# A change to a kernel

A Trainium2 kernel in Tile. Each change is traced through the code before it is run; then its result is given, and at the end why.

## The inputs

From the reference program:

~~~python
D_MODEL = 1024
BATCH = 1
SEQ = 2048
DEPTH = 1
MIX_WIDTH = D_MODEL
HG_WIDTH = MIX_WIDTH // 2
HG_HEAD_DIM = 128
HG_HEADS = HG_WIDTH // HG_HEAD_DIM
HG_CHUNK = 64
RW_WIDTH = MIX_WIDTH - HG_WIDTH
RW_HEAD_DIM = 64
RW_HEADS = RW_WIDTH // RW_HEAD_DIM
RW_DECAY_LORA = 64
RW_AAA_LORA = 64
RW_GATE_LORA = 128
RW_COLS = 3 * RW_WIDTH + RW_DECAY_LORA + RW_AAA_LORA + RW_GATE_LORA
HG_COLS = 4 * HG_WIDTH
IN_COLS = HG_COLS + RW_COLS
D_FF = 2816
CONV_WIDTH = 3
NORM_EPS = 1e-6
RW_GN_EPS = 64e-5
L2_EPS = 1e-12
kernel_name = "hybrid_hgrn2_rwkv7_convffn"
_drawn_inputs = setup_inputs
def setup_inputs(seed: int = 0) -> dict:
    key = jax.random.key(seed)
    ks = jax.random.split(key, 24)
    f32 = jnp.float32
    nrm = lambda k, s: jax.random.normal(k, s, f32)
    L = DEPTH
    return {
        "x": nrm(ks[0], (BATCH, SEQ, D_MODEL)),
        "norm1_w": 1.0 + 0.02 * nrm(ks[1], (L, D_MODEL)),
        "w_in": nrm(ks[2], (L, D_MODEL, IN_COLS)) * D_MODEL ** -0.5,
        "hg_lb_logits": 0.1 * nrm(ks[3], (L + 1, HG_WIDTH)),
        "hg_norm_w": 1.0 + 0.02 * nrm(ks[4], (L, HG_WIDTH)),
        "rw_shift_mu": jax.random.uniform(ks[5], (L, RW_COLS), f32),
        "rw_w0": jax.random.uniform(ks[6], (L, RW_WIDTH), f32, -6.5, -1.5),
        "rw_w2": 0.1 * nrm(ks[7], (L, RW_DECAY_LORA, RW_WIDTH)) * RW_DECAY_LORA ** -0.5,
        "rw_a0": 0.1 * nrm(ks[8], (L, RW_WIDTH)),
        "rw_a2": 0.1 * nrm(ks[9], (L, RW_AAA_LORA, RW_WIDTH)) * RW_AAA_LORA ** -0.5,
        "rw_g2": nrm(ks[10], (L, RW_GATE_LORA, RW_WIDTH)) * RW_GATE_LORA ** -0.5,
        "rw_k_k": 0.85 + 0.02 * nrm(ks[11], (L, RW_WIDTH)),
        "rw_k_a": 1.0 + 0.02 * nrm(ks[12], (L, RW_WIDTH)),
        "rw_r_k": 0.1 * nrm(ks[13], (L, RW_WIDTH)),
        "rw_ln_w": 1.0 + 0.02 * nrm(ks[14], (L, RW_WIDTH)),
        "rw_ln_b": 0.02 * nrm(ks[15], (L, RW_WIDTH)),
        "w_out": nrm(ks[16], (L, MIX_WIDTH, D_MODEL)) * MIX_WIDTH ** -0.5,
        "norm2_w": 1.0 + 0.02 * nrm(ks[17], (L, D_MODEL)),
        "w_up": nrm(ks[18], (L, D_MODEL, 2 * D_FF)) * D_MODEL ** -0.5,
        "conv_w": nrm(ks[19], (L, CONV_WIDTH, 2 * D_FF)) * CONV_WIDTH ** -0.5,
        "conv_b": 0.02 * nrm(ks[20], (L, 2 * D_FF)),
        "w_down": nrm(ks[21], (L, D_FF, D_MODEL)) * D_FF ** -0.5,
        "final_norm_w": 1.0 + 0.02 * nrm(ks[22], (D_MODEL,)),
    }
def setup_inputs(seed=0):
    import zlib
    import numpy as np
    out = dict(_drawn_inputs(seed))
    spreads = {}
    factors = {'norm1_w': 2.872,
     'hg_lb_logits': 8.0,
     'hg_norm_w': 28.146,
     'rw_w2': 36.64,
     'rw_a0': 3.903,
     'rw_a2': 3.794,
     'rw_k_k': 200.0,
     'rw_k_a': 7.288,
     'rw_ln_w': 200.0,
     'rw_ln_b': 200.0,
     'norm2_w': 13.934,
     'conv_b': 13.709,
     'final_norm_w': 22.571}
    for name, (base, spread) in spreads.items():
        noise = np.random.default_rng([zlib.crc32(name.encode()), seed]).standard_normal(out[name].shape)
        drawn = base * np.exp(spread * noise) if base else spread * noise
        out[name] = __import__('jax').numpy.asarray(drawn.astype(out[name].dtype))
    for name, factor in factors.items():
        out[name] = (out[name] * factor).astype(out[name].dtype)
    return out
~~~

## The kernel

This version passes the check below. Parts that the changes do not touch are left out, as marked.

~~~python
from contextlib import ExitStack
import concourse.bass as bass
import concourse.tile as tile
from concourse import mybir
from concourse._compat import with_exitstack
F32 = mybir.dt.float32
F32R = mybir.dt.float32r
BF16 = mybir.dt.bfloat16
U32 = mybir.dt.uint32
AF = mybir.ActivationFunctionType
ALU = mybir.AluOpType
AX = mybir.AxisListType
PSUM = bass.MemoryType.PSUM
DRAM = bass.MemoryType.DRAM
NOSYNC = mybir.DependencyInfo(mybir.DependencyClass.NoSync, mybir.DependencyReason.DATA)
P = 128
T = 2048
D = 1024
KD = D // P
BLK = 512
NBLK = T // BLK
FF = 2816
NFF = FF // P
TICK = 2000.0
NEG_C = -0.6065306597126334
HG_SCALE = 128.0 ** -0.5
# ... lines 27 to 33 stand in the diff
    c = np.zeros((P, C_W), np.float32)
    p = np.arange(P)[:, None]
# ... lines 36 to 41 stand in the diff
    s = p % 64
    c[:, C_S1:C_S1 + 64] = t > s
    c[:, C_S1 + 64:C_S1 + 128] = t >= s
    c[:, C_DG:C_DG + 64] = t == s
    for l in range(6):
        m = 1 << l
        tq = np.arange(64).reshape(-1, 2, m)[:, 1, :].reshape(1, 32)
        c[:, C_LV + 64 * l:C_LV + 64 * l + 32] = ((tq // (2 * m)) == (s // (2 * m))) & ((s // m) % 2 == 0)
    c[:, C_SCAN:C_SCAN + 512] = (np.arange(512) % 64 != 0)[None, :]
    return c
@with_exitstack
def tile_layer(ctx, tc, consts, x, norm1_w, w_in, hg_lb_logits, hg_norm_w, rw_shift_mu, rw_w0, rw_w2,
               rw_a0, rw_a2, rw_g2, rw_k_k, rw_k_a, rw_r_k, rw_ln_w, rw_ln_b, w_out, norm2_w, w_up,
               conv_w, conv_b, w_down, final_norm_w, out, pairs=(0, 1, 2, 3), heads=(0, 1, 2, 3),
               stages=("1", "2"), dbg=None):
    nc = tc.nc
    V, S, TE = nc.vector, nc.scalar, nc.tensor
    dma, store = nc.sync.dma_start, nc.gpsimd.dma_start
    cp = ctx.enter_context(tc.tile_pool(name="cp", bufs=1, reuse_waits="tile"))
    dp = ctx.enter_context(tc.tile_pool(name="dp", bufs=1, space=DRAM))
    pools = {}
    cx = ctx.enter_context(ExitStack())
    xp_ = cx.enter_context(tc.tile_pool(name="xp", bufs=1, reuse_waits="tile"))
    def row_tile():
        return xp_.tile([P, 4, D], F32, tag="xt", name="xt", bufs=1)
    ident = cp.tile([P, P], F32, name="ident")
    cst = cp.tile([P, C_ID], F32, name="cst")
    dma(ident, consts[:, C_ID:C_ID + P])
    first = row_tile()
    for i in range(4):
        dma(first[:, i, :], x[0, i * P:(i + 1) * P, :])
    cen = cst[:, C_CEN:C_CEN + P]
    blk1 = cst[:, C_ONE:C_ONE + P]
    s1m = cst[:, C_S1:C_S1 + P]
    dgm = cst[:, C_DG:C_DG + 64]
    scanm = cst[:, C_SCAN:C_SCAN + 512]
    ones = cp.tile([P, P], F32, name="ones")
    V.memset(ones, 1.0)
    def pst(name):
        return pools["ps"].tile([P, 512], F32, tag="mm", name=name, bufs=8)
    def eps_tile(v, name):
        t_ = cp.tile([P, 1], F32, name=name)
        V.memset(t_, v)
        return t_
    eps6 = eps_tile(1e-6, "eps6")
    epsgn = eps_tile(64e-5, "epsgn")
    tables = {AF.Exp: "natural_log_exp_and_others", AF.Ln: "natural_log_exp_and_others",
              AF.Sigmoid: "sigmoid_and_others", AF.Tanh: "sigmoid_and_others", AF.Silu: "silu_and_others"}
    tab = {"now": None, "pre": None, "uses": []}
    def act(out_, in_, func, **kw):
        want = tables.get(func)
        if want is not None and want != tab["now"]:
            pre = S.preload_act_table_set(want)
            for u_ in tab["uses"]:
                tc.add_manual_dep(pre.ins, u_.ins.name, NOSYNC, reason="table order")
            tab.update(now=want, pre=pre, uses=[])
        i_ = S.activation(out_, in_, func, **kw)
        if want is not None:
            tc.add_manual_dep(i_.ins, tab["pre"].ins.name, NOSYNC, reason="table order")
            tab["uses"].append(i_)
        return i_
    def rstd(pool, xt, name, sqt="nsq", sqb=1):
        sq = pool.tile([P, D], BF16, tag=sqt, name="nsq", bufs=sqb)
        st = pool.tile([P, 2], F32, tag="nst", name=name, bufs=8)
        act(sq, xt, AF.Square, accum_out=st[:, 0:1])
        act(st[:, 1:2], st[:, 0:1], AF.Ln, bias=eps6, scale=1.0 / D)
        act(st[:, 1:2], st[:, 1:2], AF.Exp, scale=-0.5)
        return st[:, 1:2]
    vt = cp.tile([P, P], F32, name="vt")
    off = {}
    with tc.tile_pool(name="vp", bufs=1, reuse_waits="tile") as vp, tc.tile_pool(name="ps0", bufs=1, space=PSUM, reuse_waits="tile") as pools["ps"]:
        rows = vp.tile([P, P], F32, name="rows")
        V.memset(rows, 0.0)
        n = 0
        queues = [nc.gpsimd.dma_start, S.dma_start]
        for nm, a, k in (("n1", norm1_w, 8), ("n2", norm2_w, 8), ("hgn", hg_norm_w, 4), ("mu", rw_shift_mu, 14),
                         ("w0", rw_w0, 4), ("a0", rw_a0, 4), ("kk", rw_k_k, 4), ("ka", rw_k_a, 4),
                         ("rk", rw_r_k, 4), ("lnw", rw_ln_w, 4), ("lnb", rw_ln_b, 4)):
            queues[len(off) % 2](rows[n:n + k, :], a.rearrange("o (k p) -> (o k) p", p=P))
            off[nm] = n
# ... lines 122 to 127 left out
        TE.transpose(vps[:, :P], rows, ident)
        V.tensor_copy(vt, vps[:, :P])
    def vec(nm, i):
        return vt[:, off[nm] + i:off[nm] + i + 1]
# ... lines 132 to 147 left out
    oT = [dp.tile([D, BLK], F32, name=f"oT{b}") for b in range(NBLK)]
    x1d = [dp.tile([BLK, D], F32, name=f"x1d{b}") for b in range(NBLK)]
    h2d = [dp.tile([D, BLK], F32, name=f"h2d{b}") for b in range(NBLK)]
    gd_ = [dp.tile([FF, BLK], F32, name=f"gd{b}") for b in range(NBLK)]
# ... lines 152 to 154 left out
    Sg = [[dp.tile([KH * P, BLK], F32, name=f"Sg{g}{i}") for i in range(4)] for g in range(2)]
    Tw = [dp.tile([KH * P, BLK], F32, name=f"Tw{i}") for i in range(4)]
# ... lines 157 to 160 left out
    def g_sums(tile_, g, kk):
        a11, a12, a21, a22 = (tile_(krows(gd_[2 * g + u], q, kk)) for u in range(2) for q in range(2))
# ... lines 163 to 166 left out
        for i, t_ in enumerate((a22, a11, a21, a12)):
# ... lines 168 to 171 left out
    M2 = [dp.tile([P, BLK], F32, name=f"M2{i}") for i in range(4)]
    def d_loads(s_, tile_):
        g, p, kk = steps[s_]
        _, a, b = DP[p]
        return (tile_(krows(Sg[g][a], 0, kk) if isinstance(a, int) else krows(gd_[2 * g + a[0]], a[1], kk)),
                tile_(krows(Tw[b], 0, kk) if isinstance(b, int) else wd_quarter(*b, kk)))
# ... lines 178 to 181 left out
    Ts = [[dp.tile([BLK, BLK], F32, name=f"Ts{h}{i}") for i in range(4)] for h in range(2)]
# ... lines 183 to 203 left out
    def transposed(xt, nm, psum, evict):
        n = len(xt)
        for k in range(KD):
            tp = psum()
            for i in range(n):
                TE.transpose(tp[:, i * P:(i + 1) * P], xt[i][:, k * P:(k + 1) * P], ident)
            evict(k, tp[:, :n * P], vec(nm, k))
            yield 109 * n
    def mm3(acc, lhs, rhs, first, last, skip=False):
        (lh, ll), (rh, rl) = lhs, rhs
        TE.matmul(acc, lh, rh, start=first, stop=False, skip_group_check=skip)
        TE.matmul(acc, lh, rl, start=False, stop=False, skip_group_check=skip)
        TE.matmul(acc, ll, rh, start=False, stop=last, skip_group_check=skip)
    def phase1(c1):
        hp = c1.enter_context(tc.tile_pool(name="hp", bufs=1, reuse_waits="tile"))
        wp = c1.enter_context(tc.tile_pool(name="wp", bufs=2, reuse_waits="tile"))
        sp = c1.enter_context(tc.tile_pool(name="sp", bufs=1, reuse_waits="tile"))
        rp = c1.enter_context(tc.tile_pool(name="rp", bufs=1, reuse_waits="tile"))
# ... lines 222 to 230 left out
        TTs = hp.tile([P, 16, 64], F32, name="TTs")
        Af = hp.tile([P, 4, P], F32, name="Af")
        for t_ in (TTs, Af):
# ... lines 234 to 244 left out
        def shift_mix(acc, i, y):
            mu = vec("mu", i)
            act(y, acc, AF.Copy, scale=omu[:, i:i + 1])
# ... lines 248 to 286 left out
        def ev_v(nb, j):
            def f(acc):
                t_ = stg("hv", "hv", 2)
                act(t_, acc, AF.Copy)
# ... lines 291 to 304 left out
        def out_block(nb, oh=None, ol=None, then=None):
            for i2 in range(2):
                for dh in range(2):
                    accs = [bank("pj") for _ in range(2)]
                    for k in range(KD):
                        if i2 == 0 and dh == 0 and oh is None:
                            raw = stg("sg", "oraw", 2)
                            dma(raw, oT[nb][k * P:(k + 1) * P, :])
                            split_to(hh[:, k, :], hl[:, k, :], raw)
                        if i2 == 1 and dh == 0 and oh is not None:
                            raw = stg("sg", "oraw", 2)[:, 0:256]
                            dma(raw, oT[nb][k * P:(k + 1) * P, 256:512])
# ... lines 317 to 320 left out
                        if k == KD - 2:
# ... lines 322 to 324 left out
                            for q in range(2):
                                t0 = nb * BLK + (i2 * 2 + q) * P
                                dma(xh[q], x[0, t0:t0 + P, dh * 512:dh * 512 + 512])
# ... lines 328 to 335 left out
                    for q in range(2):
                        V.tensor_add(xh[q], accs[q], xh[q])
                        r0 = (i2 * 2 + q) * P
                        dma(x1d[nb][r0:r0 + P, dh * 512:dh * 512 + 512], xh[q])
        rows = {}
        def load4(key, src, r0):
            def f():
                rows[key] = row_tile()
                for i in range(4):
                    dma(rows[key][:, i, :], src[r0 + i * P:r0 + (i + 1) * P, :])
# ... lines 346 to 354 left out
        def turn(nb):
            t_ = rows[nb]
            for k in range(KD):
                tp = bank("pj")
                for i in range(4):
                    TE.transpose(tp[:, i * P:(i + 1) * P], t_[:, i, k * P:(k + 1) * P], ident)
                act(t_[:, :, k * P:(k + 1) * P], tp.rearrange("p (i t) -> p i t", i=4), AF.Copy)
                yield 436
        def split_h(nb, k):
            src, w = rows[nb][:, :, k * P:(k + 1) * P], vec("n1", k)
            h4, l4 = (t_[:, k, :].rearrange("p (i t) -> p i t", i=4) for t_ in (hh, hl))
            act(h4, src, AF.Copy, scale=w)
# ... lines 367 to 371 left out
        def sum_load(m):
            def f():
                rows[("S", m)] = [t_.rearrange("p (k t) -> p k t", k=2) for t_ in four_tiles(row_tile())]
                for i, t_ in enumerate(rows[("S", m)]):
                    dma(t_, hsrc(0, i // 2, i % 2, 2 * m, 2))
            return f
        def sum_make(m):
            def f():
                for i, t_ in enumerate(four_sums(*rows.pop(("S", m)))):
                    dma(tdst(0, i, 2 * m, 2), t_)
            return f
        def o_take(m):
            def f():
# ... lines 385 to 388 left out
                dma(t_, oT[2][2 * m * P:2 * (m + 1) * P, 0:256].rearrange("(k p) t -> p k t", p=P))
# ... lines 390 to 392 left out
        def to_h(k, tp, w):
            act(hh[:, k, :], tp, AF.Copy, scale=w)
            V.scalar_tensor_tensor(hl[:, k, :], tp, w, hh[:, k, :].bitcast(F32), ALU.mult, ALU.subtract)
        def to_h2(nb):
            def evict(k, tp, w):
                t_ = wp.tile([P, BLK], F32, tag="wraw", name="h2", bufs=4)
                act(t_, tp, AF.Copy, scale=w)
                dma(h2d[nb][k * P:(k + 1) * P, :], t_)
            return evict
        def constants():
            dma(w2a2[0:64, :], rw_w2[0])
            dma(w2a2[64:128, :], rw_a2[0])
            dma(cst, consts[:, 0:C_ID])
            dma(g2, rw_g2[0])
# ... lines 407 to 414 left out
        def dense():
# ... lines 416 to 439 left out
            for nb in range(NBLK):
                if nb + 1 < NBLK:
                    extra += [(at[nb] + 18, ("E", load4(nb + 1, x[0], (nb + 1) * BLK))),
                              (at[nb] + 22, ("E", norm4(nb + 1))), (at[nb] + 25, ("T", nb + 1))]
                if nb >= 2:
                    extra += [(at[nb] + 6, ("E", load4(("N", nb - 2), x1d[nb - 2], 0))),
                              (at[nb] + 10, ("E", norm4(("N", nb - 2)))), (at[nb] + 11, ("N", nb - 2))]
            for m in range(2):
                extra += [(at[3] + 14 + 5 * m, ("E", sum_load(m))), (at[3] + 17 + 5 * m, ("E", sum_make(m)))]
# ... lines 449 to 453 left out
            Win = [[[dp.tile([P, 4, P], F32, name=f"Win{ct}{k2}{c}") for c in "hl"] for k2 in range(2)]
# ... lines 455 to 474 left out
            for n, jb in enumerate(jobs):
                if jb[0] == "E":
# ... lines 477 to 520 left out
        def last_dma(nb):
            return nc.gpsimd.dma_start if nb == NBLK - 1 else dma
        er0 = lambda e: 64 if e == 0 else 0
        def quads():
            return [(b, h, e, u) for b in range(4) for h in range(2) for e in range(2) for u in U]
        def col0(u, e):
            return er0(e) if u == 0 else 64 - er0(e)
        c16 = lambda t_: t_.rearrange("p u (c t) -> p (u c) t", t=64)
        v16 = lambda t_: t_.rearrange("p u (b e t) -> p (u b) e t", e=2, t=64)
        U = range(2)
        def rw_super(nb, s_):
            tl = stage[("tl", nb)]
            r, k, v = (stage.pop(("rkv", nb, s_, w)) for w in range(3))
            prs = (2 * s_, 2 * s_ + 1)
            pc = [slice(p * P, (p + 1) * P) for p in prs]
            def tile_(tag, shape, name):
                return rp.tile([P] + shape, F32, tag=tag, name=name)
            def bank2():
                return ps.tile([P, 2, BLK], F32, tag="rw", name="rw", bufs=2)
            ai = tile_("KBT", [2, 2, BLK], "ai")
            a, iW = ai[:, 0], ai[:, 1]
            bs_ = [bank2() for _ in U]
            for u in U:
                TE.matmul(bs_[u][:, 0, :], w2a2[64:128, pc[u]], tl[64:128, :], start=True, stop=True)
                TE.matmul(bs_[u][:, 1, :], w2a2[0:64, pc[u]], tl[0:64, :], start=True, stop=True)
            for u in U:
                act(a[:, u], bs_[u][:, 0, :], AF.Sigmoid, bias=vec("a0", prs[u]))
                act(iW[:, u], bs_[u][:, 1, :], AF.Sigmoid, bias=vec("w0", prs[u]))
            yield
            mk_ = tile_("M", [4, 2, BLK], "mk")
            c, km, sq = mk_[:, 0], mk_[:, 1], mk_[:, 2]
            for u in U:
                V.tensor_tensor_scan(c[:, u], scanm, iW[:, u], 0.0, ALU.mult, ALU.add)
                act(sq[:, u], k[:, u], AF.Square, scale=vec("kk", prs[u]))
                act(km[:, u], a[:, u], AF.Identity, bias=oka[:, prs[u]:prs[u] + 1], scale=vec("ka", prs[u]))
            yield
            W = tile_("UV", [16, 65], "W")
            WC = tile_("WC", [16, 1], "WC")
            V.memset(W[:, :, 0:1], 1.0)
            act(W[:, :, 1:65], c16(c), AF.Exp, scale=NEG_C)
            act(iW, c, AF.Exp, scale=-NEG_C)
            b1 = bank2()
            for u in U:
                TE.matmul(b1[:, u, :], blk1, sq[:, u], start=True, stop=True)
            V.tensor_scalar_max(sq, b1, 1e-24)
            V.tensor_mul(km, km, k)
            yield
            act(sq, sq, AF.Ln)
            act(sq, sq, AF.Exp, scale=-0.5)
            V.tensor_copy(WC, W[:, :, 64:65])
            AR = tile_("AR", [2, 2, 8, 64], "AR")
            AT, RT = AR[:, :, 0], AR[:, :, 1]
            W4 = W.rearrange("p (u c) t -> p u c t", u=2)
            r4 = lambda t_: t_.rearrange("p u (c t) -> p u c t", t=64)
            V.tensor_mul(RT, r4(r), W4[:, :, :, 1:65])
            yield
            BV = tile_("BV", [2, BLK], "BV")
            b1 = bank2()
            for u in U:
                V.scalar_tensor_tensor(BV[:, u], km[:, u], vec("rk", prs[u]), r[:, u], ALU.mult, ALU.mult)
            for u in U:
                TE.matmul(b1[:, u, :], blk1, BV[:, u], start=True, stop=True)
            for u in U:
                V.scalar_tensor_tensor(c[:, u], k[:, u], vec("kk", prs[u]), sq[:, u], ALU.mult, ALU.mult)
            yield
            V.scalar_tensor_tensor(AT, r4(c), -1.0, W4[:, :, :, 0:64], ALU.mult, ALU.mult)
            KB = tile_("KB", [8, 4, 64], "KB")
            V.tensor_mul(KB[:, :, 0::3, :], v16(km), v16(iW))
            yield
            V.tensor_mul(a, a, iW)
            V.tensor_mul(KB[:, :, 1:3, :], v16(c), v16(a))
            V.tensor_mul(BV, b1, v)
            yield
            M = tile_("M", [2, 2, 4, 2, P], "M")
            for j in range(2):
                for u in U:
                    s1 = bank2()
                    for i in range(4):
                        b, e = 2 * j + i // 2, i % 2
                        for h in range(2):
                            hr = slice(h * 64, h * 64 + 64)
                            TE.matmul(s1[:, h, i * P:i * P + P], KB[hr, 4 * u + b, 2 * e:2 * e + 2, :],
                                      AR[hr, u, :, 2 * b + e, :], start=True, stop=True)
                    for h in range(2):
                        V.tensor_mul(M[:, :, u, 2 * j:2 * j + 2, h, :].rearrange("p e b t -> p b e t"),
                                     s1[:, h].rearrange("p (b e t) -> p b e t", e=2, t=P),
                                     s1m.unsqueeze(1).unsqueeze(1).broadcast_to([P, 2, 2, P]))
# ... lines 608 to 615 stand in the diff
                    m0 = (e * 2 + q) * 16
# ... lines 617 to 623 stand in the diff
                for i in range(8):
                    TE.transpose(tp[:, i // 4, (i % 4) * P:(i % 4 + 1) * P],
                                 KB[:, 4 * u + i // 2, (i % 2) * 2:(i % 2) * 2 + 2, :], ident)
                act(KBT[:, u], tp.rearrange("p j (c t) -> p (j c) t", t=P), AF.Copy)
            yield
            RHS = tile_("KB", [8, 2, P], "RHS")
            UV = tile_("UV", [8, 2, P], "UV")
            tp = bank2()
            for u in U:
                for b in range(4):
                    TE.transpose(tp[:, u, b * P:(b + 1) * P], AT[:, u, 2 * b:2 * b + 2, :], ident)
            tpv = tp.rearrange("p u (b h t) -> p (u b) h t", h=2, t=64)
            tq = bank2()
            for u in U:
                for b in range(4):
                    TE.matmul(tq[:, u, b * P:(b + 1) * P], v[:, u, b * P:(b + 1) * P], cen, start=True, stop=True)
            tqv = tq.rearrange("p u (b t) -> p (u b) t", t=P)
            act(UV[0:64, :, 0, :], tqv[0:64], AF.Copy)
            act(UV[64:128, :, 1, :], tqv[64:128], AF.Copy)
            act(RHS[64:128, :, :, 0:64], tpv[0:64], AF.Copy)
            act(RHS[0:64, :, :, 0:64], tpv[64:128], AF.Copy)
            done["rw1"] += 1
            yield
            lv = bank2()
            for b, h, e, u in quads():
                kr, c0, sl = 64 - er0(e), col0(u, e), (b * 2 + h) * 64
                TE.matmul(lv[c0:c0 + 64, u, sl:sl + 64], M[kr:kr + 64, e, u, b, h, 0:64],
                          UV[kr:kr + 64, 4 * u + b, e, h * 64:h * 64 + 64], start=True, stop=True,
                          tile_position=(kr, c0))
            lvv = lv.rearrange("p u (b h t) -> p u b h t", h=2, t=64)
            act(RHS[:, 0:4, :, 64:128], lvv[:, 0], AF.Copy)
            for e in range(2):
                r0, c0 = er0(e), col0(1, e)
                act(RHS[r0:r0 + 64, 4:8, :, 64:128], lvv[c0:c0 + 64, 1], AF.Copy)
            yield
# ... lines 659 to 665 stand in the diff
                tmp = rp.tile([P, 144], F32, tag="etmp", name="etmp")
                tv = tmp[:, 0:nr * ncol].rearrange("m (a b) -> m a b", b=ncol)
                V.tensor_mul(tv, E[:, j, j + 1:32].unsqueeze(2).broadcast_to([P, nr, ncol]),
                             Ti[:, j, 0:ncol].unsqueeze(1).broadcast_to([P, nr, ncol]))
# ... lines 670 to 690 stand in the diff
            for b, h, e, u in quads():
# ... lines 692 to 710 stand in the diff
                for e in range(2):
                    r0 = er0(e)
                    c0 = r0 + 32 * u
# ... lines 714 to 719 stand in the diff
                TE.matmul(qus[u][c0:c0 + 64, b // 2, sl:sl + P], TTs[r0:r0 + 64, u * 8 + b * 2 + h, :],
                          RHS[r0:r0 + 64, 4 * u + b, h, :], start=True, stop=True, tile_position=(r0, c0))
            quv = [qus[u].rearrange("p j (b h t) -> p (j b) h t", h=2, t=P) for u in U]
            act(M[:, 0, 0, :, :, 0:64], quv[0][:, :, :, 0:64], AF.Copy)
            for e in range(2):
                r0, c0 = er0(e), col0(1, e)
                act(M[r0:r0 + 64, 0, 1, :, :, 0:64], quv[1][c0:c0 + 64, :, :, 0:64], AF.Copy)
            for u in U:
                for e in range(2):
                    r0, c0 = er0(e), col0(u, e)
                    act(UV[r0:r0 + 64, 4 * u:4 * u + 4, e, :].rearrange("p b (h t) -> p b h t", t=64),
                        quv[u][c0:c0 + 64, :, :, 64:128], AF.Copy)
            yield
            for u in U:
                Q, G = M[:, 0, u, :, :, 0:64], M[:, 1, u, :, :, 0:64]
                yg = bank2()
                for w in range(2):
                    for b in range(4):
                        for e in range(2):
                            rs_ = slice(er0(e), er0(e) + 64)
                            sl = w * 256 + b * 64
                            for h in range(2):
                                rhs = (M[rs_, e, u, b, h, 64:128] if w == 0
                                       else KBT[rs_, u, 2 * b + e, h * 64:h * 64 + 64])
                                TE.matmul(yg[h * 64:h * 64 + 64, e, sl:sl + 64], Q[rs_, b, h, :], rhs,
                                          start=True, stop=True, tile_position=(er0(e), h * 64))
                ygv = yg.rearrange("p e (w b t) -> p w e b t", w=2, t=64)
                V.tensor_add(G.rearrange("p b e t -> p e b t"), ygv[:, 1],
                             dgm.unsqueeze(1).unsqueeze(1).broadcast_to([P, 2, 4, 64]))
                RTe = RT[:, u].rearrange("p (b e) t -> p e b t", e=2)
                V.tensor_add(RTe, ygv[:, 0], RTe)
            yield
            XH = tile_("XH", [2, 9, 64], "XH")
            V.tensor_copy(XH[:, :, 0, :], Xc[:, 2 * s_:2 * s_ + 2, :])
            xp, yp = bank2(), bank2()
            for u in U:
                for ch in range(8):
                    b, e = ch // 2, ch % 2
                    for h in range(2):
                        TE.matmul(xp[h * 64:h * 64 + 64, u, ch * 64:ch * 64 + 64], KBT[:, u, ch, h * 64:h * 64 + 64],
                                  UV[:, 4 * u + b, e, h * 64:h * 64 + 64], start=ch == 0, stop=False,
                                  tile_position=(0, h * 64), skip_group_check=True)
            for u in U:
                for ch in range(8):
                    b, e = ch // 2, ch % 2
                    for h in range(2):
                        TE.matmul(yp[h * 64:h * 64 + 64, u, ch * 64:ch * 64 + 64],
                                  UV[:, 4 * u + b, e, h * 64:h * 64 + 64], M[:, e, u, b, h, 64:128], start=ch == 0,
                                  stop=False, tile_position=(0, h * 64), skip_group_check=True)
            yield
            WC2 = WC.rearrange("p (u c) t -> p u c t", u=2)
            for ch in range(8):
                b, e = ch // 2, ch % 2
                cs_ = slice(ch * 64, ch * 64 + 64)
                for u in U:
                    for h in range(2):
                        hr = slice(h * 64, h * 64 + 64)
                        TE.matmul(xp[hr, u, cs_], M[hr, 1, u, b, e, 0:64], XH[hr, u, ch, :], start=False,
                                  stop=ch == 7, tile_position=(h * 64, h * 64), skip_group_check=True)
                V.tensor_mul(XH[:, :, ch + 1, :], xp[:, :, cs_], WC2[:, :, ch].broadcast_to([P, 2, 64]))
                yield
            V.tensor_copy(Xc[:, 2 * s_:2 * s_ + 2, :], XH[:, :, 8, :])
            for u in U:
                for ch in range(8):
                    cs_ = slice(ch * 64, ch * 64 + 64)
                    for h in range(2):
                        hr = slice(h * 64, h * 64 + 64)
                        TE.matmul(yp[hr, u, cs_], XH[hr, u, ch, :], RT[hr, u, ch, :], start=False, stop=ch == 7,
                                  tile_position=(h * 64, h * 64), skip_group_check=True)
            yo = tile_("KB", [2, 2, BLK], "yo")
            y1, y2 = yo[:, 0], yo[:, 1]
            act(y1, yp, AF.Square)
            yield
            b1 = bank2()
            for u in U:
                TE.matmul(b1[:, u, :], blk1, y1[:, u], start=True, stop=True)
            act(y1, b1, AF.Ln, bias=epsgn, scale=1.0 / 64)
            act(y1, y1, AF.Exp, scale=-0.5)
            V.tensor_mul(y2, yp, y1)
            for u in U:
# ... lines 800 to 805 left out
            for u in U:
                TE.matmul(gm[:, u, :], g2[:, pc[u]], gdt, start=True, stop=True)
# ... lines 808 to 812 left out
        def hg_unit(nb, j):
            q, f, v, gg = (stage.pop((n_, nb, j)) for n_ in "qfvg")
            k = rp.tile([P, BLK], F32, tag="hk", name="hk")
            V.tensor_scalar(k, f, -1.0, 1.0, ALU.mult, ALU.add)
            VT = rp.tile([P, 4, P], F32, tag="VT", name="VT")
            tp = bank("hg")
            for b in range(4):
                TE.transpose(tp[:, b * P:(b + 1) * P], v[:, b * P:(b + 1) * P], ident)
            act(VT, tp.rearrange("p (b t) -> p b t", t=P), AF.Copy)
            yield
            A = rp.tile([P, 4, 64], F32, tag="hA", name="A")
            Pf = f
            Sf = rp.tile([P, BLK], F32, tag="Sf", name="Sf")
            V.memset(Sf.rearrange("p (n e) -> p n e", e=2)[:, :, 1:2], 1.0)
            def scaled(l):
                m = 1 << l
                X = rp.tile([P, BLK], F32, tag="hX", name="hX", bufs=3)
# ... lines 830 to 832 left out
                if l == 0:
                    act(vw(X)[:, :, 0, :], vw(k)[:, :, 0, :], AF.Copy)
                    act(vw(Sf)[:, :, 0, :], vw(Pf)[:, :, 1, :], AF.Copy)
                else:
                    V.tensor_mul(vw(X)[:, :, 0, :], vw(k)[:, :, 0, :], vw(Sf)[:, :, 0, :])
                    V.tensor_mul(vw(Sf)[:, :, 0, :], vw(Sf)[:, :, 0, :],
                                 vw(Pf)[:, :, 1, m - 1:m].broadcast_to([P, n_, m]))
                V.tensor_mul(vw(Pf)[:, :, 1, :], vw(Pf)[:, :, 1, :],
                             vw(Pf)[:, :, 0, m - 1:m].broadcast_to([P, n_, m]))
                return X
            def level(lp, off, kt, qt, l=None):
                w = 64 if l is None else 32
                for b in range(4):
                    for e in range(2):
# ... lines 847 to 853 left out
                        TE.matmul(o, kt[:, t0:t0 + 64], qs, start=True, stop=True, tile_position=(0, e * 64))
            def take(l, lp, off):
                m = 1 << l
                mk = cst[:, C_LV + 64 * l:C_LV + 64 * l + 32].bitcast(U32).rearrange("p (n m) -> p n m", m=m)
                V.copy_predicated(A.rearrange("p b (n e m) -> p b n e m", e=2, m=m)[:, :, :, 1, :],
                                  mk.unsqueeze(1).broadcast_to([P, 4, 32 // m, m]),
# ... lines 860 to 868 left out
            V.tensor_mul(A, l0[:, 0:256].rearrange("p (b t) -> p b t", t=64), dgm.unsqueeze(1).broadcast_to([P, 4, 64]))
# ... lines 870 to 881 left out
            act(Af[0:64, :, 0:64], A[0:64], AF.Copy)
            act(Af[64:128, :, 64:128], A[64:128], AF.Copy)
# ... lines 884 to 888 left out
            KT = rp.tile([P, 4, P], F32, tag="Sf", name="KT")
            tp = bank("hg")
            lp = bank("hg")
            for b in range(4):
                TE.transpose(tp[:, b * P:(b + 1) * P], k[:, b * P:(b + 1) * P], ident)
            for b in range(4):
                TE.matmul(lp[0:64, b * 64:b * 64 + 64], X[:, b * P:b * P + 64], X[:, b * P + 64:b * P + 128],
                          start=True, stop=True, tile_position=(0, 0))
            act(KT, tp.rearrange("p (b t) -> p b t", t=P), AF.Copy)
            act(Af[0:64, :, 64:128], lp[0:64, 0:256].rearrange("p (b t) -> p b t", t=64), AF.Copy)
            yield
            SH = rp.tile([P, 5, P], F32, tag="SH", name="SH")
            V.tensor_copy(SH[:, 0, :], Sc[:, j, :])
            sps = bank("hg")
            for b in range(4):
                TE.matmul(sps[:, b * P:(b + 1) * P], KT[:, b, :], VT[:, b, :], start=True, stop=True)
# ... lines 905 to 910 left out
            for b in range(4):
                ts_ = slice(b * P, (b + 1) * P)
                TE.matmul(op[:, ts_], VT[:, b, :], Af[:, b, :], start=True, stop=False)
                TE.matmul(op[:, ts_], SH[:, b, :], q[:, ts_], start=False, stop=True)
            sq = rp.tile([P, BLK], F32, tag="hk", name="osq")
# ... lines 916 to 918 left out
            TE.matmul(ms, ones, sq, start=True, stop=True)
# ... lines 920 to 965 left out
    if dbg is not None and "oT" in dbg:
        for b in range(NBLK):
            for r0 in [j * P for j in heads] + [512 + p * P for p in pairs]:
                dma(dbg["oT"][r0:r0 + P, b * BLK:(b + 1) * BLK], oT[b][r0:r0 + P, :])
# ... lines 970 to 975 left out
    with ExitStack() as c2:
        wr = c2.enter_context(tc.tile_pool(name="wr2", bufs=1, reuse_waits="tile"))
        hp = c2.enter_context(tc.tile_pool(name="hp2", bufs=1, reuse_waits="tile"))
        hr = c2.enter_context(tc.tile_pool(name="hr2", bufs=1, reuse_waits="tile"))
        uw = c2.enter_context(tc.tile_pool(name="uw2", bufs=1, reuse_waits="tile"))
        B_ = {}
        for nm in ("h0", "h1", "h4", "l4", "h2", "l2", "h6", "l0", "l1", "h3", "l3", "l6", "h5", "l5"):
            B_[nm] = hp.tile([P, 4, BLK], F32 if nm[1] == "2" else F32R, tag="B" + nm, name="B" + nm)
        Bh, Bl = ([B_[f"{c}{i}"] for i in range(7)] for c in "hl")
        loader = [dma]
# ... lines 986 to 995 left out
        def up_raw(fb):
            A = []
            for u in range(2):
                for q in range(2):
                    raw = wr.tile([P, 4, P], F32, tag="uraw", name="uraw", bufs=6)
                    c0 = u * FF + fb * P
                    loader[0](raw, w_up[0, q * 512:q * 512 + 512, c0:c0 + P].rearrange("(k p) c -> p k c", p=P))
                    A.append(raw)
            return A
        with tc.tile_pool(name="op", bufs=1, reuse_waits="tile") as op_:
# ... lines 1006 to 1015 left out
            def load(t_, src):
                i_ = dma(t_, src)
# ... lines 1018 to 1022 left out
            def ring(nm, src):
                t_, n_ = rings[nm]
# ... lines 1025 to 1045 left out
            for dh in range(2):
                accs = [pst("wacc") for _ in range(4)]
                for n, k in enumerate((0, 1, 4, 5, 2, 3, 6, 7)):
# ... lines 1049 to 1059 left out
                    if dh == 1 and n == 4:
                        for i, (lo_, hi_) in enumerate(((0, 88), (88, 176))):
                            vps = pst("cps")
                            TE.transpose(vps[:, 0:88], crow[i], ident[0:88, 0:88])
# ... lines 1064 to 1072 left out
                for i in range(4):
                    V.tensor_add(xt[i], accs[i], xt[i])
                    dma(x1d[b][i * P:(i + 1) * P, dh * 512:dh * 512 + 512], xt[i])
        with tc.tile_pool(name="up", bufs=1, reuse_waits="tile") as up:
# ... lines 1077 to 1082 left out
            def norm_last(b, i2):
                xt = []
                def load():
                    for q in range(2):
                        xt.append(up.tile([P, D], F32, tag="xt2", name="xt2", bufs=2))
                        dma(xt[q], x1d[b][(i2 * 2 + q) * P:(i2 * 2 + q + 1) * P, :])
                def scale(q):
                    V.tensor_scalar_mul(xt[q], xt[q], rstd(hr, xt[q], "nst", "br", 6))
                def evict(k, tp, w):
                    t_ = hr.tile([P, 256], F32, tag="br", name="h2", bufs=6)
                    act(t_, tp, AF.Copy, scale=w)
                    dma(h2d[b][k * P:(k + 1) * P, i2 * 256:i2 * 256 + 256], t_)
                g = transposed(xt, "n2", lambda: pst("tp"), evict)
                aside_of([load, None, lambda: scale(0), lambda: scale(1), None, None] + [lambda: next(g)] * KD)
            def four(srcs, make, dsts):
                ts = []
                aside_of([lambda: ts.extend(raw_(v) for v in srcs), None,
                          lambda: make(ts, 0), lambda: (make(ts, 1), [dma(d, t_) for d, t_ in dsts(ts)]), None])
# ... lines 1101 to 1117 left out
            def sums(g, kk):
                ts = []
                ops = ((1, V.tensor_add, 0, 1), (0, V.tensor_sub, 2, 0), (2, V.tensor_sub, 1, 2), (3, V.tensor_sub, 3, 2))
                def op(d, f, a, b, i):
                    f(ts[d], ts[a], ts[b])
                    dma(krows(Sg[g][i], 0, kk), ts[d])
# ... lines 1124 to 1142 left out
            def between():
# ... lines 1144 to 1152 left out
                for i in range(4):
                    t_ = raw_(None)
                    act(t_, accs[i], AF.Copy)
                    dma(M2[i], t_)
                yield
            def weight_sums(a11, a21, a22):
                s1, s2 = (uw.tile([P, 4, P], F32, tag=nm, name=nm, bufs=1) for nm in ("s1", "s2"))
# ... lines 1160 to 1162 left out
            def run():
# ... lines 1164 to 1169 left out
                for n in range(2 * NFF + 1):
                    h, fb = n // NFF, n % NFF
                    if n < 2 * NFF:
                        a11, a12, a21, a22 = A0 if n == 0 else up_raw(fb)
                        ops = {}
                        def operand(nm, src, ops=ops):
                            ops[nm] = split(uw, src, [P, 4, P], "uw", 5)
                            rebuild(2)
                        def prod(acc, nm, bi, first, n=n, ops=ops):
# ... lines 1179 to 1181 left out
                            (wh, wl), bh, bl = ops.pop(nm), Bh[bi], Bl[bi]
# ... lines 1183 to 1191 left out
                        def part(acc, tag):
                            m = up.tile([P, BLK], F32, tag=tag, name=tag, bufs=1)
                            act(m, acc, AF.Copy)
# ... lines 1195 to 1197 left out
                        if n == 0:
# ... lines 1199 to 1204 left out
                            loader[0] = dma
# ... lines 1206 to 1233 left out
                    def late(h=h, fb=fb, operand=operand, prod=prod, acc_a=acc_a, acc_d=acc_d, a22=a22, a12=a12, cg=cg,
# ... lines 1235 to 1237 left out
                        act(cv[:, 2:2 + BLK], acc_a, AF.Copy)
# ... lines 1239 to 1257 left out
                        for b in range(2):
                            (dma if end is None else nc.gpsimd.dma_start)(gd_[2 * h + b][fb * P:(fb + 1) * P, :],
                                                                  ys[0][:, b * BLK:(b + 1) * BLK])
            run()
    with tc.tile_pool(name="dn", bufs=1, reuse_waits="tile") as dn:
        ops, xts, pend, m2 = {}, {}, [], {}
        N = len(steps)
        def d_raw(tag):
            def f(src):
                t_ = dn.tile([P, BLK], F32, tag=tag, name=tag, bufs=6)
                dma(t_, src)
# ... lines 1269 to 1272 left out
        def load(s_):
            if s_ < N and s_ not in raws:
                g, p, kk = steps[s_]
                raws[s_] = d_loads(s_, d_raw("draw"))
                if p == 0 and kk in XT or p == 2 - g and kk in (1, 3, 5, 7):
                    u, i = (0, XT.index(kk)) if p == 0 else (1, kk // 2)
                    t_ = dn.tile([P, D], F32, tag="xt3", name="xt3", bufs=12)
                    dma(t_, x1d[2 * g + u][i * P:(i + 1) * P, :])
# ... lines 1281 to 1288 left out
        def finish(g, u, i):
# ... lines 1290 to 1292 left out
            (dma if g else store)(out[0, t0:t0 + P, :], t_)
# ... lines 1294 to 1306 left out
        for s_ in range(DS, DS + 4):
# ... lines 1308 to 1311 left out
        dma(fw, final_norm_w.unsqueeze(0).broadcast_to([P, D]))
        sums_at = {KH + 6 * j + 2: EARLY + j for j in range(KH - EARLY)}
        for s_ in range(DS, N):
# ... lines 1315 to 1333 left out
            if (g, p) == (0, 2):
                if kk == 0:
                    for i in range(4):
                        m2[i] = dn.tile([P, BLK], F32, tag="m2", name="m2", bufs=4)
                        dma(m2[i], M2[i])
# ... lines 1339 to 1369 left out
~~~

## The check

Each version is built for the chip and then run in the instruction-level simulator with its race detector on. The run must end, and the outputs must be finite and agree with the reference within bounds. A version can fail by a data race, a semaphore race, a deadlock, NaN or inf, wrong values, a read of memory that it has not written, or a refusal by the build. The simulator fills memory that was never written with NaN and refuses most reads of bytes that still belong to an earlier tile. Tile gives a tile its slot at its first write; tiles of one tag take their slots in the order in which the code first writes them, while other ready work may be reordered; a deadlock over slots is found when the kernel is built.

## Change 1, to the kernel above

~~~diff
--- before.py
+++ after.py
@@ -27,7 +27,8 @@
 C_CEN, C_ONE, C_S1, C_DG = 0, 128, 256, 384
 C_LV = 448
 C_SCAN = C_LV + 6 * 64
-C_ID = C_SCAN + 512
+C_PAR = C_SCAN + 512
+C_ID = C_PAR + 2
 C_W = C_ID + 128
 def make_consts():
     import numpy as np
@@ -36,6 +37,8 @@
     q = np.arange(P)[None, :]
     same = ((p // 64) == (q // 64)).astype(np.float32)
     c[:, C_ID:C_ID + P] = p == q
+    for f in range(2):
+        c[:, C_PAR + f] = np.arange(P) % 2 == f
     c[:, C_CEN:C_CEN + P] = (p == q) - same / 64.0
     c[:, C_ONE:C_ONE + P] = same
     t = np.arange(64)[None, :]
@@ -608,8 +611,6 @@
                     yield
             E = rp.tile([P, 32, 32], F32, tag="E", name="E")
             Ed = dp.tile([64, 32, 32], F32, tag="Ed", name="Ed", bufs=2)
-            T0d = dp.tile([2, 64, 32, 16], F32, tag="T0d", name="T0d", bufs=2)
-            T1d = dp.tile([64, 16, 2, 32], F32, tag="T1d", name="T1d", bufs=2)
             for e in range(2):
                 for q in range(2):
                     r0 = er0(e) + 32 * q
@@ -617,7 +618,7 @@
                     dma(Ed[m0:m0 + 16].rearrange("m s t -> s m t"),
                         M[r0:r0 + 32, e, :, :, :, 32 * q:32 * q + 32].rearrange("p u b h t -> p (u b h) t"))
             for f in range(2):
-                dma(E[64 * f:64 * f + 64], Ed)
+                dma(E[f:P:2], Ed)
             KBT = tile_("KBT", [2, 8, P], "KBT")
             for u in U:
                 tp = bank2()
@@ -659,7 +660,8 @@
             Ti = rp.tile([P, 32, 16], F32, tag="Ti", name="Ti")
             V.memset(Ti, 0.0)
             for f in range(2):
-                V.memset(Ti[64 * f:64 * f + 64].rearrange("m a b -> m (a b)")[:, 16 * f:16 * f + 496:33], 1.0)
+                V.tensor_copy(Ti.rearrange("m a b -> m (a b)")[:, 16 * f:16 * f + 496:33],
+                              cst[:, C_PAR + f:C_PAR + f + 1].broadcast_to([P, 16]))
             yield
             for j in range(31):
                 nr, ncol = 31 - j, j // 2 + 1
@@ -670,21 +672,14 @@
                 V.tensor_add(Ti[:, j + 1:32, 0:ncol], Ti[:, j + 1:32, 0:ncol], tv)
                 if j % 4 == 3:
                     yield
-            TiT = rp.tile([P, 16, 32], F32, tag="E", name="TiT")
-            dma(T0d.rearrange("f m t c -> (f m) t c"), Ti)
-            act(TiT, Ti.rearrange("m a b -> m b a"), AF.Copy)
-            for f in range(2):
-                dma(T1d[:, :, f, :], TiT[64 * f:64 * f + 64])
-            TZ = tile_("XH", [2, 2, 4, 2, 32], "TZ")
-            for e in range(2):
-                r0 = er0(e)
-                for f in range(2):
-                    dma(TZ[r0:r0 + 32, 0].rearrange("p u b h t -> p (u b h) t")[:, :, 16 * f:16 * f + 16],
-                        T0d[f, 32 * e:32 * e + 16].rearrange("m t c -> t m c"))
-                for q in range(2):
-                    m0 = (e * 2 + q) * 16
-                    dma(TTs[r0 + 32 * q:r0 + 32 * q + 32, :, 32 * q:32 * q + 32],
-                        T1d[m0:m0 + 16].rearrange("m c f t -> (c f) m t"))
+            TZ = tile_("XH", [16, 16, 2], "TZ")
+            V.transpose(TZ.rearrange("p c m f -> p (c m f)"), Ti.rearrange("m t c -> m c t"))
+            ZT = tile_("E", [16, 32], "ZT")
+            TZm = TZ.rearrange("p c m f -> p m c f")
+            for q in (1, 0):
+                for e in range(2):
+                    r0 = er0(e) + 32 * q
+                    V.transpose(TTs[r0:r0 + 32, :, 32 * q:32 * q + 32], TZm[r0:r0 + 32])
             for _ in range(2):
                 yield
             z = bank2()
@@ -692,19 +687,19 @@
                 r0 = er0(e)
                 c0, sl = r0 + 32 - 32 * u, u * 256 + (b * 2 + h) * 32
                 TE.matmul(z[c0:c0 + 32, 0, sl:sl + 32], M[r0:r0 + 32, e, u, b, h, 32:64],
-                          TZ[r0:r0 + 32, 0, u, b, h, :], start=True, stop=True, tile_position=(r0, c0))
+                          TZm[r0:r0 + 32, u * 8 + b * 2 + h], start=True, stop=True, tile_position=(r0, c0))
             for u in U:
                 for e in range(2):
                     r1 = er0(e) + 32
                     c0 = r1 - 32 * u
-                    act(TZ[r1:r1 + 32, 1, u].rearrange("p b h (c f) -> p (b h) f c", f=2),
-                        z[c0:c0 + 32, 0, u * 256:u * 256 + 256].rearrange("p (s f c) -> p s f c", f=2, c=16), AF.Copy)
+                    act(ZT[r1:r1 + 32, 8 * u:8 * u + 8],
+                        z[c0:c0 + 32, 0, u * 256:u * 256 + 256].rearrange("p (s t) -> p s t", t=32), AF.Copy)
             yield
             z2 = bank2()
             for b, h, e, u in quads():
                 r0 = er0(e)
                 c0, sl = r0 + 32 * u, u * 256 + (b * 2 + h) * 32
-                TE.matmul(z2[c0:c0 + 32, 0, sl:sl + 32], TZ[r0 + 32:r0 + 64, 1, u, b, h, :],
+                TE.matmul(z2[c0:c0 + 32, 0, sl:sl + 32], ZT[r0 + 32:r0 + 64, u * 8 + b * 2 + h, :],
                           TTs[r0 + 32:r0 + 64, u * 8 + b * 2 + h, 32:64], start=True, stop=True,
                           tile_position=(r0 + 32, c0))
             for u in U:
@@ -714,6 +709,10 @@
                     act(TTs[r0:r0 + 32, 8 * u:8 * u + 8, 32:64],
                         z2[c0:c0 + 32, 0, u * 256:u * 256 + 256].rearrange("p (s t) -> p s t", t=32), AF.Copy)
             yield
+            if nb == 0 and s_ == 0:
+                for nm, t_, sh in (("dbgM", M, [P, 4096]), ("dbgZT", ZT, [P, 512]), ("dbgTZ", TZ, [P, 512]), ("dbgTT", TTs, [P, 1024])):
+                    d_ = dp.tile(sh, F32, name=nm)
+                    dma(d_, t_.rearrange({"dbgM": "p a b c d e -> p (a b c d e)", "dbgZT": "p a b -> p (a b)", "dbgTZ": "p a b c -> p (a b c)", "dbgTT": "p a b -> p (a b)"}[nm]))
             qus = [bank2() for _ in U]
             for b, h, e, u in quads():
                 r0, c0, sl = er0(e), col0(u, e), ((b % 2) * 2 + h) * P
~~~

### Trace

1. Hunks in order.
 - Constants: C_PAR is two new columns after C_SCAN, and C_ID moves up by 2. make_consts fills them with the partition parity.
 - T0d and T1d (DRAM) are removed. The E loads become `E[f:P:2]`.
 - The Ti diagonal is set from cst by tensor_copy instead of two memsets.
 - TiT and its DRAM bounce are removed. TZ (tag XH, [16,16,2]) comes from one `V.transpose`. ZT (tag E, [16,32]) is new. TTs is written by four `V.transpose` calls.
 - The z matmul takes TZm. The z evacuation goes to ZT rows r1, and z2 reads ZT.
 - A dump is added for nb == 0, s_ == 0: M, ZT, TZ and TTs go to new DRAM tiles.

2. Constants. C_SCAN = 448+384 = 832, C_PAR = 1344, C_ID = 1346, C_W = 1474. cst is [P, C_ID], and `dma(cst, consts[:, 0:C_ID])` covers 1344 and 1345. ident reads C_ID onward. Both follow the names, and the writer of the parity columns is that one DMA. This closes.

3. Does the Ti diagonal stay right? Slice 16f : 16f+496 : 33 holds 16 elements.
 - f=0: offsets 0, 33, ..., 495, so a=2i, b=i.
 - f=1: offsets 16, 49, ..., 511, so a=2i+1, b=i.
 - Row parity f gets 1 at t=2b+f, and the other parity gets 0 over the memset zeros.
 - The source is a [P,1] column broadcast to 16, on VectorE from SBUF.
 This matches partition = 2m+f. It closes.

4. `dma(E[f:P:2], Ed)`: partitions f, f+2, ..., 126+f, 64 in all, against Ed with 64 rows. The partition step sits in dim 0, as the Trainium skill's SBUF page asks for reaching other partitions; this is a DMA, so the compute-engine rule of one-row steps does not bind it. The two loads are disjoint and together fill E. This closes.

5. First transpose. VectorE transposes independent 32x32 blocks (the Trainium skill, VectorE page). The input view for each c has 32 t values, so TZ[32k+t, c, i] = Ti[32k+i, t, c], i = 2m'+f. The free size is 16·32 = 512 on both sides. Block k holds Ed rows m = 16k to 16k+15. Inside a block the layout is consistent.

6. Which unit lands in which block? The unchanged line is `m0 = (e * 2 + q) * 16`, with `er0 = lambda e: 64 if e == 0 else 0`.
 - e=0, q=0: m0=0, k=0, data at partitions 0..31. The reader uses r0 = er0(0)+0 = 64.
 - e=0, q=1: m0=16, k=1, partitions 32..63. The reader uses 96.
 - e=1, q=0: m0=32, k=2, partitions 64..95. The reader uses 0.
 - e=1, q=1: m0=48, k=3, partitions 96..127. The reader uses 32.
 The old code moved them through `T0d[f, 32 * e:32 * e + 16]` and `T1d[m0:m0 + 16]` into rows r0. A block transpose never leaves its 32 partitions, and `TZm[r0:r0 + 32]` picks the same partitions it writes in TTs. So the e=0 rows of TTs and TZ hold the inverses of e=1 and the reverse. The z product then pairs M of one e with the inverse of the other. The values are finite but wrong.

7. Second transposes. For row group r0, block m': input TZ[r0+t, c, m', f], 32 elements in order (c f). Output TTs[r0+2c+f, m', 32q+t]. That is the old "(c f) m t" order, 16·32 elements each way. The output has 2 free dims and the input view 3; the Trainium skill does not say that the builder rejects this, and the first transpose has the same kind of difference. No refusal can be shown.

8. z matmul: the rhs TZm[r0:r0+32, s] is [32,16,2], 32 columns. z columns are now t = 2c+f in natural order, and ZT takes them with the same order. z2 reads ZT rows r0+32:r0+64 as lhsT, written by the act at r1 = er0(e)+32. For e=1 the rows are 32..63, for e=0 they are 96..127; u=0 fills s 0..7, u=1 fills 8..15. All bytes that z2 reads are written. The q=0 slice of TZ, rows r0..r0+31, is written by the full transpose.

9. Slots. ZT has tag E, whose earlier tile is E, last read in the j loop by `E[:, j, j + 1:32]`, before ZT's first write by the act. TZ in tag XH ends before `XH` is written; its readers are the transposes, z and the dump. There is no circular wait: E and TZ are finished in code order. The removed DMAs carried only their own waits, and the transposes get theirs from Tile. VectorE queue neighbours Ti add, TZ transpose and TTs transposes are tracked dependencies.

10. The dump. `if nb == 0 and s_ == 0` holds once in a normal run. Shapes: M 2·2·4·2·128 = 4096, TZ 16·16·2 = 512, TTs 16·64 = 1024, ZT 16·32 = 512; all fit.
 - M is fully written by the masked multiplies over e, u, b, h.
 - TZ has all 128 partitions from the first transpose.
 - TTs: the hp tile is initialised in the loop `for t_ in (TTs, Af)`, whose body is left out; z2 reads only its diagonal block, and qus already reads all its rows.
 - ZT: who writes rows 0..31 and 64..95? Its only writer is the act at `ZT[r1:r1 + 32, ...]`, with r1 = 96 and 32. Nothing else writes ZT before `dma(d_, t_...)`, which reads all 128 partitions × 512 elements.

11. What sits in ZT rows 0..31 and 64..95? Tag E has one buffer in rp. The earlier tile E, [P,32,32], filled 4096 bytes of each partition; ZT takes the first 2048. Those rows still belong to E, and the simulator refuses a read of such bytes. The dump is reached in the first rw_super on any schedule.

12. Weighing. Two faults are certain: the e swap of step 6, seen only when outputs are compared, and the dump's read of half of ZT, met while the first unit runs. The second comes first. Forecast: the run stops on a read of ZT rows that still hold tile E's data; without that, wrong values would follow.

Verdict before the run: it reads memory that it has not written, or goes out of bounds (chance of passing: 2 in 100).

### Result

The version read memory that it had not written, or went out of bounds.

~~~text
RuntimeError: Attempt to read data for sbuf tensor ZT_1523 (id: 210) accessed memory that's potentially conflicting with
  - E_1022 (line 612, id: 131)
~~~

## Trying a fix

Steps 10 and 11 found it: the read of ZT_1523 that meets E_1022 (line 612) is the `dbgZT` dump. It should cover only rows 32 to 63 and 96 to 127. Step 6's swap is mended as well, by `m0 = r0 // 2` in the Ed stores.

~~~diff
--- before.py
+++ after.py
@@ -615,5 +615,5 @@
                 for q in range(2):
                     r0 = er0(e) + 32 * q
-                    m0 = (e * 2 + q) * 16
+                    m0 = r0 // 2
                     dma(Ed[m0:m0 + 16].rearrange("m s t -> s m t"),
                         M[r0:r0 + 32, e, :, :, :, 32 * q:32 * q + 32].rearrange("p u b h t -> p (u b h) t"))
@@ -711,7 +711,10 @@
             yield
             if nb == 0 and s_ == 0:
-                for nm, t_, sh in (("dbgM", M, [P, 4096]), ("dbgZT", ZT, [P, 512]), ("dbgTZ", TZ, [P, 512]), ("dbgTT", TTs, [P, 1024])):
+                for nm, t_, sh in (("dbgM", M, [P, 4096]), ("dbgTZ", TZ, [P, 512]), ("dbgTT", TTs, [P, 1024])):
                     d_ = dp.tile(sh, F32, name=nm)
-                    dma(d_, t_.rearrange({"dbgM": "p a b c d e -> p (a b c d e)", "dbgZT": "p a b -> p (a b)", "dbgTZ": "p a b c -> p (a b c)", "dbgTT": "p a b -> p (a b)"}[nm]))
+                    dma(d_, t_.rearrange({"dbgM": "p a b c d e -> p (a b c d e)", "dbgTZ": "p a b c -> p (a b c)", "dbgTT": "p a b -> p (a b)"}[nm]))
+                for r1 in (32, 96):
+                    dz = dp.tile([32, 512], F32, name=f"dbgZT{r1}")
+                    dma(dz, ZT[r1:r1 + 32].rearrange("p a b -> p (a b)"))
             qus = [bank2() for _ in U]
             for b, h, e, u in quads():
~~~

The dump now reads only the ZT rows that the evacuations fill. With `m0 = r0 // 2`, the block of M rows at r0 lands in Ed rows r0/2 to r0/2+15, so in E partitions r0 to r0+31, and both block transposes keep it there. Each product then pairs M with its own inverse. What is left is a layout slip that the stopped run hid, or trouble with the debug tiles; both look unlikely. Chance of passing: 85 in 100.

The patched version passed the check.

The run confirms that the patched version ends with right values in the simulator; it was not run on a chip. The patch cures both faults: the dump reads only written rows of ZT, and the Ed stores put each block where its reader looks. Neither hunk was tested alone, so the `m0` hunk rests on the code. Given up are only the unwritten rows of ZT in the dump, which becomes two tiles of 32 rows.

## Why change 1 failed

For most reads, the dump's DMA included, a tile may be read only where it has been written itself. The rule is the checker's, in the stated check. Before the change there was no ZT and no dump: the act wrote those rows into TZ, and the only consumer of the evacuated z rows was z2, which takes just the 32 rows per e that the act fills.

A chip would not be harmed by this read: by the code it copies stale bytes into dbgZT, which no printed line reads.

The second fault has its own rule, from the Trainium skill's VectorE page: the transpose works in independent 32x32 blocks, so data stay in their 32 partitions. The DRAM bounce through T0d and T1d used to carry them to the reader's rows: `T0d[f, 32 * e:32 * e + 16]` and `T1d[m0:m0 + 16]` picked out the units that the Ed stores had placed there, so that `m0` did not have to match the reader's partitions. The wrong pairing of e would give wrong values on a chip too; by the code only, since no run showed it alone.

The trace in hindsight. The forecast of the stop was right. Steps 10 and 11 decided it.

Step 6 recounts correctly: with `(e * 2 + q) * 16`, e=0 lands on partitions 0 to 63 while the readers use `er0(0)` = 64. The patched version lacks this fault: over the loop's order `m0 = r0 // 2` gives 32, 48, 0, 16, so each block starts at partition r0. The stopped run did not show the wrong values.

The pass settles step 7's doubt about differing free dimensions in the transposes; they build and give right values in the simulator. Step 10 left the TTs initialisation to left-out lines; the patched version still dumps all of TTs and passes.

To carry over. When a debug dump of whole tiles is added, compare each tile's written partitions with the full range the dump reads, above all for a tile that reuses a tag. When a DRAM bounce gives way to a 32x32 block transpose, check that the data already sits in the partition block its reader uses.
